# A change to a kernel

A Trainium2 kernel in raw Bass. Each change is traced through the code before it is run; then its result is given, and at the end why.

## The inputs

From the reference program:

~~~python
D_MODEL = 1024
BATCH = 1
SEQ = 512
DEPTH = 2
DEC_BATCH = 8
DEC_SEQ = 8
PAST_LEN = 4096
PAGE_SIZE = 128
N_MIXERS = 2
N_MLSTM = (DEPTH + 1) // 2
N_S5 = DEPTH // 2
M_HEADS = 8
QK_DIM = D_MODEL // 2
V_DIM = D_MODEL
DK = QK_DIM // M_HEADS
DV = V_DIM // M_HEADS
MLSTM_CHUNK = 64
IN_COLS = 2 * QK_DIM + 2 * V_DIM + 2 * M_HEADS
S5_GROUP = 16
S5_GROUPS = D_MODEL // S5_GROUP
S5_STATE = 64
DT_MIN = 0.001
DT_MAX = 0.1
D_FF = 4 * D_MODEL
EPS = 1e-6
kernel_name = "mlstm_s5_hybrid_decode_step"
~~~

The reference program's inputs, by name, type and shape:

~~~text
x_prompt: float32 [1, 512, 1024]
x_sample: float32 [8, 8, 1024]
state_mlstm_C: float32 [1, 8, 8, 64, 128]
state_mlstm_n: float32 [1, 8, 8, 64]
state_mlstm_m: float32 [1, 8, 8]
state_s5_re: float32 [1, 8, 64, 64]
state_s5_im: float32 [1, 8, 64, 64]
norm_mix_g: float32 [2, 1024]
norm_ffn_g: float32 [2, 1024]
norm_final_g: float32 [1024]
mlstm_w_in: float32 [1, 1024, 3088]
mlstm_b_i: float32 [1, 8]
mlstm_b_f: float32 [1, 8]
mlstm_head_norm_g: float32 [1, 1024]
mlstm_w_out: float32 [1, 1024, 1024]
s5_lambda_re: float32 [1, 64, 64]
s5_lambda_im: float32 [1, 64, 64]
s5_log_dt: float32 [1, 64]
s5_b_re: float32 [1, 64, 64, 16]
s5_b_im: float32 [1, 64, 64, 16]
s5_c_re: float32 [1, 64, 16, 64]
s5_c_im: float32 [1, 64, 16, 64]
s5_d: float32 [1, 1024]
s5_w_glu: float32 [1, 1024, 2048]
ffn_w_up: float32 [2, 1024, 4096]
ffn_w_down: float32 [2, 4096, 1024]
~~~

## The kernel

This version passes the check below. Parts that the changes do not touch are left out, as marked.

~~~python
from contextlib import ExitStack
import numpy as np
import concourse.bass as bass
from concourse import mybir
ALU = mybir.AluOpType
ACT = mybir.ActivationFunctionType
F32 = mybir.dt.float32
F32R = mybir.dt.float32r
P = 128
D = 1024
KT = D // P
B = 8
T = 8
TS = B * T
L = 512
N = TS + L
HN = N // 2
COLS = N // T
# ... lines 19 to 26 left out
GC = 16
SP = 64
GP = G // 2
EPS = 1e-6
PAD = (T - 1) * GC
TAPS = PAD + T * GC
# ... lines 33 to 38 left out
I_GLU = 97
# ... lines 40 to 42 left out
def build(nc, x_prompt, x_sample, st_C, st_n, st_m, st_re, st_im, g_mix, g_ffn, g_fin, w_in, b_i, b_f,
          g_head, w_out, lam_re, lam_im, log_dt, b_re, b_im, c_re, c_im, s5_d, w_glu, w_up, w_down,
          y_prompt, y_sample, p_C, p_n, p_m, p_re, p_im, s_C, s_n, s_m, s_re, s_im):
    d_taps = nc.dram_tensor("d_taps", (D, TAPS), F32, kind="Internal").ap()
    d_u = nc.dram_tensor("d_u", (D, T, COLS), F32, kind="Internal").ap()
    d_y = nc.dram_tensor("d_y", (D, T, COLS), F32, kind="Internal").ap()
# ... lines 49 to 53 left out
    ctx = ExitStack()
    with ctx:
        def sb(name, shape, dt=F32, stack=None):
            return (stack or ctx).enter_context(nc.sbuf_tensor(name, shape, dt))
# ... lines 58 to 68 left out
        s5s = sb("s5s", [P, 7, GP])
        cT = sb("cT", [P, 2, GP, GC])
# ... lines 71 to 76 left out
        A_RE, A_IM, CF_RE, CF_IM, MAG8, COS8, SIN8 = range(7)
# ... lines 78 to 81 left out
        with ExitStack() as late_taps:
            late = sb("late", [P, 2, KT, N], stack=late_taps)
# ... lines 84 to 90 left out
        with ExitStack() as mixer:
            qkvo = sb("qkvo", [P, 25, N], stack=mixer)
            with ExitStack() as lam:
# ... lines 94 to 97 left out
                craw = sb("craw", [P, 2, KT, 2, SP], stack=lam)
# ... lines 99 to 102 left out
            Kblk = sb("Kblk", [TS, 2, B, DK], stack=mixer)
# ... lines 104 to 108 left out
            MB = sb("MB", [TS, B], stack=mixer)
            st5 = sb("st5", [P, 8, 5], stack=mixer)
            Is = sb("Is", [TS, E1], stack=mixer)
        with ExitStack() as s5_mem:
            EC = sb("EC", [P, GP, SP], stack=s5_mem)
            ES = sb("ES", [P, GP, SP], stack=s5_mem)
            bb = sb("bb", [P, 2, GP, GC], stack=s5_mem)
            PW = sb("PW", [P, 3, T + 1, GP], stack=s5_mem)
            CA = sb("CA", [P, 2, GP, T + 1, GC], stack=s5_mem)
# ... lines 118 to 120 left out
            h0 = sb("h0", [P, 2, B, GP], stack=s5_mem)
            with ExitStack() as ffn_mem:
# ... lines 123 to 125 left out
                braw = sb("braw", [P, 2, GP, GC], stack=ffn_mem)
                braw_row = braw[:, 1].rearrange("p g c -> p (g c)")
                dsel = braw_row[:, 96:112]
                dterm = braw[:, 0, 0:KT, :]
                ptmp = sb("ptmp", [P, 2, N], stack=ffn_mem)
            rowsel = ptmp[:, 0, 0:11 * GC]
# ... lines 132 to 139 stand in the diff
            with ExitStack() as glu_mem:
                gbuf = sb("gbuf", [P, N], stack=glu_mem)
                sbuf = sb("sbuf", [P, N], stack=glu_mem)
                tb2 = sb("tb2", [P, N], stack=glu_mem)
                ys = sb("ys", [TS, D], stack=glu_mem)
        E = qkvo[:, 16 - KT:16, :].rearrange("p a n -> p (a n)")[:, 0:2688].rearrange("p (s n) -> p s n", s=2)
# ... lines 146 to 148 left out
            Vtok = sb("Vtok", [P, 5, H, E1], stack=att)
            Ktok = sb("Ktok", [P, 5, 4, P], stack=att)
            Cst = sb("Cst", [P, 2, 4, E1], stack=att)
        with ExitStack() as s5_a:
            U2 = sb("U2", [P, G, COLS], stack=s5_a)
# ... lines 154 to 164 stand in the diff
            ktap = sb("ktap", [P, KT, TAPS], stack=taps_mem)
        with ExitStack() as fin_mem:
            xf = sb("xf", [P, KT, N], stack=fin_mem)
            ybuf = sb("ybuf", [P, NB, D], stack=fin_mem)
        finished = [ys] + [ybuf[:, i] for i in range(NB)]
        ps = ctx.enter_context(nc.psum_tensor("ps", [P, 8, 512], F32))
# ... lines 171 to 178 left out
        def sems(names):
            return [ctx.enter_context(nc.semaphore(n)) for n in names.split()]
        (x_in, vec_in, lam_in, craw_in, nrow_in, gate_in, b_in, st5_in) = sems(
            "x_in vec_in lam_in craw_in nrow_in gate_in b_in st5_in")
        (dve_step, act_step, pool_step) = sems(
            "dve_step act_step pool_step")
        (const_done, xt_done, x_ready, vec_pe, vec_ready, lam_pe, lam_act, lam_dve, craw_pe, craw_ready) = sems(
            "const_done xt_done x_ready vec_pe vec_ready lam_pe lam_act lam_dve craw_pe craw_ready")
        (whi_done, w_ready, slab_done) = sems(
            "whi_done w_ready slab_done")
        (sq_done, sq0_done, sq7_done, acc_done, xhi_done, xg_ready, stat_done, rms_done, R_ready) = sems(
            "sq_done sq0_done sq7_done acc_done xhi_done xg_ready stat_done rms_done R_ready")
        (scaled, squared, hhi_done, hid_ready) = sems(
            "scaled squared hhi_done hid_ready")
        (gate_pe, gate_act, am_ready, q4_clear, q4_ready, m_ready, dec_rhs, tk_pe, ex_ready) = sems(
            "gate_pe gate_act am_ready q4_clear q4_ready m_ready dec_rhs tk_pe ex_ready")
        (att_const, kv_done, kv_act, kv_dve, osig_act, osig_ready, us_done, us_arg, us_exp, es_ready) = sems(
            "att_const kv_done kv_act kv_dve osig_act osig_ready us_done us_arg us_exp es_ready")
        (u_done, s_done, exp_done, p_done, p_masked) = sems(
            "u_done s_done exp_done p_done p_masked")
        (qblk_ready, ncol_ready, pv_done, ot_act, ot_ready, ssq_done, ms_ready, rstd_ready, htok_ready,
         ht_done, hf_ready) = sems(
            "qblk_ready ncol_ready pv_done ot_act ot_ready ssq_done ms_ready rstd_ready htok_ready ht_done "
            "hf_ready")
        (kws_ready, upa_done, upb_done, cb_done, c_new, n_pe, n_rows) = sems(
            "kws_ready upa_done upb_done cb_done c_new n_pe n_rows")
        (bb_done, pool_pre, taps_done, kt_act, taps_set, taps_out, h0_act) = sems(
# ... lines 206 to 220 stand in the diff
            def link(self, ins):
                self.n += 1
                ins.then_inc(self.own, 1)
                self.eng.wait_ge(self.own, self.n)
        def load_slab(sp, base, j, src):
            s = base % 2
            if base >= 2:
                sp.wait_ge(w_ready, base - 1 + 2 * j)
            sp.dma_start(raw[:, s], src).then_inc(raw_in[s], 16)
        def split_hi(act, base, j):
            s = base % 2
            if base >= 2:
                act.wait_ge(slab_done, base - 1 + 2 * j)
            act.wait_ge(raw_in[s], 16 * (base // 2 + 1) + 16 * j)
            nc.scalar.activation(whi[:, s], raw[:, s], ACT.Copy).then_inc(whi_done, 1)
        def split_lo(dve, base, j):
            s = base % 2
            dve.wait_ge(whi_done, base + 1 + 2 * j)
            nc.vector.tensor_tensor(wlo[:, s], raw[:, s], whi[:, s].bitcast(F32),
                                    ALU.subtract).then_inc(w_ready, 1)
        def product(pe, base, j, rhs, ready=None, ks=range(KT)):
            s = base % 2
            hi, lo = rhs
            if 0 in ks:
                pe.wait_ge(w_ready, base + 1 + 2 * j)
                if base >= 2:
                    pe.wait_ge(ps_free[s], base // 2 + j)
# ... lines 248 to 255 left out
            if KT - 1 in ks:
                last.then_inc(slab_done, 1)
# ... lines 258 to 267 left out
        def inv_rms(dve, n):
            dve.wait_ge(rms_done, n + 1)
            nc.vector.reciprocal(R[:], R[:]).then_inc(R_ready, 1)
# ... lines 271 to 275 left out
        X_SLABS = {1: (I_OUT, 1), 2: (I_FFN[0] + 56, 1), 3: (I_GLU + 1, 2), 4: (I_FFN[1] + 56, 1)}
        def wait_x(eng, stage, q, j=0):
            if stage == 0:
                eng.wait_ge(x_ready, q + 1)
            else:
                base, step = X_SLABS[stage]
                base += step * q
                eng.wait_ge(ps_free[base % 2], base // 2 + 1 + step * j)
# ... lines 284 to 288 left out
        def prep_lo(dve, k, n, v):
            dve.wait_ge(xhi_done, KT * n + 1 + k)
            nc.vector.scalar_tensor_tensor(tile(xg_lo, k), tile(x, k), gain(v, k), tile(xg_hi, k).bitcast(F32),
                                           ALU.mult, ALU.subtract).then_inc(xg_ready, 1)
        sq0 = (sqb[:], qkvo[:, 23])
        ACC0 = (0, 8, 16, 23, 31, 38)
        def square_sums(pool, stage):
# ... lines 296 to 299 left out
            for k in range(1, ACC0[stage + 1] - n0):
# ... lines 301 to 305 left out
                    sq = sqb[:]
                else:
                    pool.wait_ge(sq0_done, k)
                    sq = sq0[k % 2]
                nc.gpsimd.tensor_tensor(acc[:], acc[:], sq, ALU.add).then_inc(acc_done, 1)
# ... lines 311 to 317 stand in the diff
        OFF = [0, 512, 1024, 896]
        block = ctx.enter_context(nc.Block())
        @block.sync
        def _(sp):
            sp.dma_start(xtok[0:TS, 0, :], x_sample.rearrange("b t d -> (b t) d")).then_inc(x_in, 16)
# ... lines 323 to 330 left out
            with nc.allow_non_contiguous_dma(reason="80 numbers"):
                sp.dma_start(gs[:, M0:M0 + B], st_m[0].rearrange("b h -> h b")).then_inc(gate_in, 16)
                sp.dma_start(gs[:, BI:BI + 1], b_i.rearrange("a h -> h a")).then_inc(gate_in, 16)
                sp.dma_start(gs[:, BF:BF + 1], b_f.rearrange("a h -> h a")).then_inc(gate_in, 16)
            for ri, a in enumerate((c_re, c_im)):
                for dup in range(2):
                    sp.dma_start(craw[:, ri, :, dup, :],
# ... lines 338 to 347 left out
            def load_state(h):
                s = h % 2
                if h < 2:
                    sp.wait_ge(slab_done, 25)
                else:
                    sp.wait_ge(c_out[s], 16 * 3 * (h // 2))
                for b2 in range(2):
                    sp.dma_start(Cst[b2 * DK:(b2 + 1) * DK, s, :, 0:DV],
                                 st_C[0, b2::2, h].rearrange("b d e -> d b e")).then_inc(c_in[s], 16)
# ... lines 357 to 359 left out
            with nc.allow_non_contiguous_dma(reason="72 numbers"):
                sp.dma_start(s_m[0].rearrange("b h -> h b"), gs[:, MPT:MPT + B]).then_inc(out_done, 16)
                sp.dma_start(p_m[0].rearrange("b h -> h b"), gs[:, MPT + B:MPT + B + 1]).then_inc(out_done, 16)
            for h in range(H):
                s = h % 2
                sp.wait_ge(c_new, h + 1)
                for b2 in range(2):
                    sp.dma_start(s_C[0, b2::2, h].rearrange("b d e -> d b e"),
                                 Cst[b2 * DK:(b2 + 1) * DK, s, :, 0:DV]).then_inc(c_out[s], 16)
                sp.dma_start(p_C[0, 0, h], CP[:, s, :]).then_inc(c_out[s], 16)
# ... lines 370 to 399 left out
            for s in range(2):
                sp.wait_ge(c_out[s], 16 * 3 * 4)
            for ri, a in enumerate((b_re, b_im)):
                for g2 in range(2):
                    sp.dma_start(braw[g2 * SP:(g2 + 1) * SP, ri],
                                 a[0].rearrange("(a b) p c -> b p a c", b=2)[g2]).then_inc(b_in, 16)
            for hf in range(2):
                for ri, a in enumerate((st_re, st_im)):
                    sp.dma_start(srow[:, 2 * ri + hf, :],
# ... lines 409 to 415 stand in the diff
                                 d_u.rearrange("(g c) t b -> t c g b", c=GC)[T - 1 - i, :, g]).then_inc(u2_in[half], 16)
            for k in range(KT):
                if k < 6:
# ... lines 419 to 425 stand in the diff
                sp.dma_start(d_u[k * P:(k + 1) * P].rearrange("p t b -> p (t b)"), unat[:, k]).then_inc(u_out, 16)
# ... lines 427 to 445 stand in the diff
                for k in groups[n]:
                    if k >= 2:
                        sp.wait_ge(gel_done, k - 1)
                    if k == 1:
                        sp.wait_ge(r2_pe, 1)
# ... lines 451 to 458 stand in the diff
                    sp.dma_start(d_y[first * P:(last + 1) * P].rearrange("(g c) t b -> t c g b", c=GC)[i],
                                 U2[i * GC:(i + 1) * GC, 8 * first:8 * last + 8, :]).then_inc(y2_out[n % 2], 16)
                fetch_y(n)
            for i in range(2):
                load_slab(sp, I_GLU + 2 + i, 0, slab_glu[:, :, P + D * (1 - i):2 * P + D * (1 - i)])
            sp.wait_ge(ssend_rows, 1)
            for hf in range(2):
                for ri, a in enumerate((s_re, s_im)):
                    sp.dma_start(a[0].rearrange("b (a g) p -> (b a) (g p)", g=2)[hf * P:(hf + 1) * P],
                                 srow[:, 2 * ri + hf, :]).then_inc(out_done, 16)
            for ri, a in enumerate((p_re, p_im)):
                sp.dma_start(a[0, 0].rearrange("(a g) p -> a (g p)", g=2), prow[ri * GP:(ri + 1) * GP, :]).then_inc(out_done, 16)
            with sp.Fori(0, 6) as j:
                for i in range(2):
                    load_slab(sp, I_GLU + 4 + i, j, slab_glu[:, :, bass.ds(2 * P + D * (1 - i) + j * P, P)])
# ... lines 474 to 481 left out
            sp.wait_ge(c_out[0], 16 * 3 * 4)
            sp.wait_ge(c_out[1], 16 * 3 * 4)
        @block.gpsimd
        def _(pool):
# ... lines 486 to 506 left out
            own.link(nc.gpsimd.affine_select(out=MB[:], in_=MB[:], compare_op=ALU.is_ge, fill=0.0, base=0,
                                             pattern=[[-T, B]], channel_multiplier=1))
            own.link(nc.gpsimd.affine_select(out=MB[:], in_=MB[:], compare_op=ALU.is_ge, fill=0.0, base=T - 1,
                                             pattern=[[T, B]], channel_multiplier=-1))
            own.link(nc.gpsimd.tensor_copy(Msk[:].rearrange("s (b t) -> s b t", b=B),
                                           MB[:].unsqueeze(2).to_broadcast([TS, B, T])))
            nc.gpsimd.affine_select(out=Msk[:], in_=Msk[:], compare_op=ALU.is_ge, fill=0.0, base=0,
                                    pattern=[[1, TS]], channel_multiplier=-1).then_inc(att_const, 1)
            pool.wait_ge(slab_done, 25)
            nc.gpsimd.memset(Vtok[:, :, :, DV:E1], 1.0).then_inc(att_const, 1)
            pool.wait_ge(osig_act, 1)
            for h in range(H):
                nc.gpsimd.tensor_scalar(qkvo[:, 16 + h], qkvo[:, 16 + h], 1.0, 0.5, ALU.add, ALU.mult).then_inc(osig_ready, 1)
# ... lines 520 to 527 left out
            def n_column(h):
                pool.wait_ge(c_in[h % 2], 32 * (h // 2 + 1))
# ... lines 530 to 532 left out
            nc.gpsimd.tensor_tensor(es, es, Msk[:].unsqueeze(1).to_broadcast([TS, H, TS]), ALU.mult).then_inc(es_ready, 1)
# ... lines 534 to 545 left out
            def keys(h):
# ... lines 547 to 549 left out
                kc = slice(h % 2 * DK, (h % 2 + 1) * DK)
                own.link(nc.gpsimd.tensor_tensor(Kws[0:TS, s, 0, :], Ktok[0:TS, 0, h // 2, kc],
                                                 EX[0:TS, 0, h:h + 1].to_broadcast([TS, DK]), ALU.mult))
                own.link(nc.gpsimd.tensor_tensor(Kws[:, s, 1:5, :], Ktok[:, 1:5, h // 2, kc],
                                                 EX[:, 1:5, h:h + 1].to_broadcast([P, NB, DK]), ALU.mult))
                nc.gpsimd.tensor_tensor(Kblk[:, s], Kws[0:TS, s, 0, :].unsqueeze(1).to_broadcast([TS, B, DK]),
                                        MB[:].unsqueeze(2).to_broadcast([TS, B, DK]), ALU.mult).then_inc(kws_ready, 1)
# ... lines 557 to 583 left out
            for s in range(2):
                pool.wait_ge(c_out[s], 16 * 3 * 4)
# ... lines 586 to 625 left out
            pool.wait_ge(slab_done, I_FFN[0] + 56)
# ... lines 627 to 633 left out
            def gains(k):
# ... lines 635 to 640 left out
                if k:
                    pool.wait_ge(gs_ready, k)
                if k >= 2:
                    pool.wait_ge(gt_done, k - 1)
# ... lines 645 to 649 left out
                t(im, im, tmp, ALU.add).then_inc(gs_ready, 1)
# ... lines 651 to 654 left out
            nc.gpsimd.tensor_tensor(own_tap, own_tap, dterm, ALU.add).then_inc(taps_set, 1)
            gains(1)
            own.link(nc.gpsimd.memset(rowsel, 0.0))
            nc.gpsimd.memset(rowsel[:, 7 * GC:8 * GC], 1.0).then_inc(row_sel, 1)
# ... lines 659 to 661 left out
            nc.gpsimd.memset(rho[:], 0.0).then_inc(s5_set, 1)
            for k in range(2, KT):
                gains(k)
            pool.wait_ge(h_ready, KT)
            pool.wait_ge(gt_done, KT)
            pool.wait_ge(gs_ready, KT)
# ... lines 668 to 680 left out
        def _(act):
# ... lines 682 to 720 left out
            nc.scalar.activation(gs[:, DEC:DEC + B], gs[:, DEC:DEC + B], ACT.Exp).then_inc(gate_act, 1)
# ... lines 722 to 732 left out
            nc.scalar.activation(dcy[DK:P], ps[DK:P, 6, 0:64].rearrange("p (h b c) -> p h b c", h=H, c=2)[:, :, :, 1],
                                 ACT.Copy).then_inc(ex_ready, 1)
            act.wait_ge(ps_free[0], 12)
            act.wait_ge(ps_free[1], 11)
# ... lines 737 to 739 left out
            act.wait_ge(ps_free[1], 12)
            act.wait_ge(ps_free[0], 13)
            nc.scalar.activation(qkvo[:, 22:24, :], qkvo[:, 22:24, :], ACT.Tanh, scale=0.5).then_inc(osig_act, 1)
            for i in range(0, 12, 2):
                act.wait_ge(kv_done, i + 1)
                r = 2 * (i % 4)
                if i < 4:
                    nc.scalar.activation(Ktok[:, 1:5, i, :], ps[:, r, :].rearrange("p (i c) -> p i c", i=NB), ACT.Copy)
                    nc.scalar.activation(Ktok[0:TS, 0, i, :], ps[0:TS, r + 1, 0:P], ACT.Copy).then_inc(kv_act, 1)
                else:
                    nc.scalar.activation(Vtok[:, 1:5, i - 4, 0:DV], ps[:, r, :].rearrange("p (i c) -> p i c", i=NB), ACT.Copy)
                    nc.scalar.activation(Vtok[0:TS, 0, i - 4, 0:DV], ps[0:TS, r + 1, 0:P], ACT.Copy).then_inc(kv_act, 1)
# ... lines 752 to 760 left out
            def head_hi(h):
                act.wait_ge(hf_ready, h + 1)
                nc.scalar.activation(hid_hi[:, h], qkvo[:, 16 + h], ACT.Copy).then_inc(hhi_done, 1)
# ... lines 764 to 766 left out
            for h in range(H + 1):
# ... lines 768 to 776 left out
                if h < H:
# ... lines 778 to 780 left out
                    nc.scalar.activation(OT[:, 1:4, :], ps[:, 4, 0:3 * E1].rearrange("p (i c) -> p i c", i=3), ACT.Copy)
                    nc.scalar.activation(OT[:, 4, :], ps[:, 5, 0:E1], ACT.Copy)
                    nc.scalar.activation(Is[:], ps[0:TS, 5, 2 * E1:3 * E1], ACT.Copy, scale=EX[0:TS, 0, 64 + h:65 + h]).then_inc(ot_act, 1)
# ... lines 784 to 786 left out
            nc.scalar.activation(TK[0:32, 0, :], ps[0:32, 6, 256:384], ACT.Copy)
            nc.scalar.activation(TK[0:H, 1, 0:DK], ps[0:H, 7, 0:DK], ACT.Copy).then_inc(n_rows, 1)
# ... lines 789 to 792 left out
            def up_act(base, j, e, n, first=False):
                s = base % 2
                act.wait_ge(slab_done, base + 1 + 2 * j)
                nc.scalar.activation(halves(rbuf[:]), slab_ps(s), ACT.Relu).then_inc(ps_free[s], 1)
# ... lines 797 to 803 left out
            def gains_out(k):
                s = k % 2
                act.wait_ge(gt_done, k + 1)
                if k >= 2:
                    act.wait_ge(v_done, k - 1)
                elif k == 0:
                    act.wait_ge(u_out, 16 * 4)
                nc.scalar.activation(GT[:, s].rearrange("p (r q) c -> p r (q c)", r=2), ps[:, GB[k]:GB[k] + 2, :],
                                     ACT.Copy).then_inc(gt_ready, 1)
            def ffn_act(l):
                up, down = I_FFN[l], I_FFN[l] + 8
                def tile_up(base, j, e, k, first=False):
                    up_act(base, j, e, l, first)
                    nc.scalar.activation(tile(hid_hi, k), qbuf[:], ACT.Copy).then_inc(hhi_done, 1)
# ... lines 818 to 829 left out
                if l == 0:
# ... lines 831 to 833 left out
                    nc.scalar.activation(h0[:].rearrange("p r b g -> p (r b g)"), ps[:, 4, :], ACT.Copy).then_inc(h0_act, 1)
                    for r in range(2):
                        nc.scalar.activation(ktap[:, 4 * r:4 * r + 4, PAD:TAPS], ps[:, 6 + r, :].rearrange("p (k c) -> p k c", k=4),
                                             ACT.Copy).then_inc(kt_act, 1)
# ... lines 838 to 846 left out
            for s in range(2):
                act.wait_ge(c_out[s], 16 * 3 * 4)
            ffn_act(0)
            def gelu(k):
                act.wait_ge(yn_in[k % 2], 16 * (k // 2 + 1))
# ... lines 852 to 873 stand in the diff
            with act.Fori(0, 4) as j:
                for q in range(2):
                    base = I_GLU + 2 * q
                    split_hi(act, base + 2, 2 * j)
                    act.wait_ge(slab_done, base + 1 + 4 * j)
                    act.wait_ge(ps_free[0], I_GLU // 2 + 1 + q + 2 * j)
                    nc.scalar.activation(halves(gbuf[:]), slab_ps(1), ACT.Tanh, scale=0.5).then_inc(ps_free[1], 1)
# ... lines 881 to 890 left out
            for i in range(5):
                n = TS if i == 0 else P
                act.wait_ge(yt_done, i + 1)
                nc.scalar.activation(finished[i][:, 0:512], ps[0:n, YB[i], :], ACT.Copy, scale=fin[0:n, i:i + 1]).then_inc(y_act, 1)
        @block.vector
        def _(dve):
# ... lines 897 to 900 left out
            dtb = dt2[:, 1, :].unsqueeze(2).to_broadcast([GP, 2, SP])
# ... lines 902 to 906 left out
            for r, shift in ((7, 0.0), (8, 0.25)):
                own.link(V.tensor_scalar(t6, lidt, 1.0 / (2 * np.pi), shift, ALU.mult, ALU.add))
                own.link(V.tensor_scalar(t6, t6, MAGIC, None, ALU.add))
                own.link(V.tensor_scalar(t6, t6, -MAGIC, None, ALU.add))
                own.link(V.scalar_tensor_tensor(lg[:, r, :], t6, -TWO_PI_HI, lidt, ALU.mult, ALU.add))
                own.link(V.scalar_tensor_tensor(lg[:, r, :], t6, -TWO_PI_LO, lg[:, r, :], ALU.mult, ALU.add))
            own.link(V.tensor_scalar(lg[:, 8, :], lg[:, 8, :], float(np.pi / 2), None, ALU.add))
# ... lines 914 to 928 left out
            def scale_in(base, j, t):
                s = base % 2
                dve.wait_ge(slab_done, base + 1 + 2 * j)
                V.tensor_tensor(halves(tile(qkvo, t)), slab_ps(s), halves(R[:]), ALU.mult).then_inc(ps_free[s], 1)
# ... lines 933 to 945 left out
            V.tensor_scalar(halves(gw[:, LI, :]), ps[0:8, 4:6, 0:HN], gs[:, BI:BI + 1], None, ALU.add)
            dve.wait_ge(gate_act, 1)
            own.link(V.tensor_scalar(halves(gw[:, LF, :]), ps[0:8, 6:8, 0:HN], gs[:, BF:BF + 1], 0.0, ALU.add, ALU.min))
            own.link(V.tensor_tensor(gw[:, LF, :], gw[:, LF, :], gw[:, GT1, :], ALU.subtract))
            dve.wait_ge(am_ready, 1)
            own.link(V.tensor_tensor_scan(gw[:, BC, :], gw[:, AM, :], gw[:, LF, :], 0.0, ALU.mult, ALU.add))
            first = slice(0, TS + 1, T)
            own.link(V.tensor_tensor(gw[:, GT2, 0:9], gw[:, LF, first], gs[:, M0:M0 + 9], ALU.add))
# ... lines 954 to 956 left out
            own.link(V.tensor_tensor_scan(gw[:, MM, :], gw[:, LF, :], gw[:, GT1, :], 0.0, ALU.add, ALU.max))
# ... lines 958 to 961 left out
            V.tensor_copy(gs[:, MPT:MPT + B], gw[:, MM, T - 1:TS:T])
            V.tensor_copy(gs[:, MPT + B:MPT + B + 1], gw[:, MM, N - 1:N])
            own.link(V.tensor_tensor(u, gw[:, BC, :], gw[:, MM, :], ALU.subtract))
            own.link(V.tensor_tensor(Q4[0:8, :], gw[:, LI, :], gw[:, BC, :], ALU.subtract))
            own.link(V.tensor_tensor(gw[:, GT2, 0:TS].rearrange("h (b t) -> h b t", b=B),
                                     Q4[0:8, 0:TS].rearrange("h (b t) -> h b t", b=B),
                                     u[:, T - 1:TS:T].unsqueeze(2).to_broadcast([8, B, T]), ALU.add))
            own.link(V.tensor_scalar(gw[:, GT2, TS:N], Q4[0:8, TS:N], u[:, N - 1:N], None, ALU.add))
            V.tensor_copy(Q4[32:40, :], gw[:, GT2, :])
            V.tensor_scalar(Q4[64:72, :], gw[:, MM, :], -1.0, None, ALU.mult)
            own.link(V.tensor_tensor(gw[:, GT1, 0:TS].rearrange("h (b t) -> h b t", b=B),
                                     u[:, 0:TS].rearrange("h (b t) -> h b t", b=B),
                                     gs[:, M0:M0 + B].unsqueeze(2).to_broadcast([8, B, T]), ALU.add))
            V.tensor_tensor(gs[:, DEC:DEC + B], u[:, T - 1:TS:T], gs[:, M0:M0 + B], ALU.add).then_inc(m_ready, 1)
            V.tensor_copy(Q4[96:104, 0:TS], gw[:, GT1, 0:TS]).then_inc(q4_ready, 1)
            def c_columns(ri):
                dve.wait_ge(craw_pe, ri + 1)
                for g2 in range(2):
                    hf = slice(g2 * SP, (g2 + 1) * SP)
                    last = V.tensor_copy(cT[hf, ri], ps[hf, 6:8, :].rearrange("p b (q g c) -> p (b q) g c", g=2, c=GC)[:, :, g2, :])
# ... lines 982 to 1014 left out
            V.tensor_copy(s5s[:].rearrange("p v k -> p (v k)"), ps[:, 5, 0:224]).then_inc(craw_ready, 1)
# ... lines 1016 to 1020 left out
            V.tensor_tensor(gw[:, LF, 0:64].rearrange("k (h b) -> k h b", h=H),
                            ident[0:8, 0:8].unsqueeze(2).to_broadcast([8, H, B]),
                            gs[:, DEC:DEC + B].unsqueeze(1).to_broadcast([8, H, B]), ALU.mult).then_inc(dec_rhs, 1)
# ... lines 1024 to 1038 left out
            def weights(h):
# ... lines 1040 to 1042 left out
                flat = ps[:].rearrange("p b c -> p (b c)")
# ... lines 1044 to 1046 left out
            def decayed(h, b4, new):
                c = Cst[:, h % 2, b4, :]
                return V.scalar_tensor_tensor(c, c, dcy[:, h, b4:b4 + 1], new, ALU.mult, ALU.add)
# ... lines 1050 to 1056 left out
            def states_b(h):
                dve.wait_ge(upb_done, h + 1)
                if h >= 2:
                    dve.wait_ge(c_out[h % 2], 16 * 3 * (h // 2))
# ... lines 1061 to 1070 left out
            def gated_lo(h):
                dve.wait_ge(hhi_done, h + 1)
                V.tensor_tensor(hid_lo[:, h], qkvo[:, 16 + h], hid_hi[:, h].bitcast(F32), ALU.subtract).then_inc(hid_ready, 1)
            dve.wait_ge(us_done, 1)
            V.tensor_tensor(Es.rearrange("s (h t) -> s h t", h=H), ps[0:TS, 7, :].rearrange("s (h t) -> s h t", h=H),
                            TK[0:TS, 0, 0:H].unsqueeze(2).to_broadcast([TS, H, TS]), ALU.add).then_inc(us_arg, 1)
# ... lines 1077 to 1080 left out
            def head_norm(h):
                own.link(V.scalar_tensor_tensor(st5[:, 0, :], OT[:, :, DV], -1.0, OT[:, :, DV], ALU.mult, ALU.max))
                own.link(V.tensor_tensor(st5[:, 0, :], st5[:, 0, :], EX[:, :, 32 + h], ALU.max))
                own.link(V.reciprocal(st5[:, 1, :], st5[:, 0, :]))
# ... lines 1085 to 1087 left out
                V.tensor_scalar(st5[:, 4, :], st5[:, 3, :], 1.0 / DV, EPS, ALU.mult, ALU.add).then_inc(ms_ready, 1)
            def normed(h):
                dve.wait_ge(rstd_ready, h + 1)
                own.link(V.tensor_tensor(st5[:, 7, :], st5[:, 5, :], st5[:, 1, :], ALU.mult))
                V.tensor_tensor(Htok[:], OT[:, :, 0:DV], st5[:, 7, :].unsqueeze(2).to_broadcast([P, 5, DV]),
                                ALU.mult).then_inc(htok_ready, 1)
            for h in range(H + 1):
# ... lines 1095 to 1104 left out
                if h < H:
                    dve.wait_ge(ot_act, h + 1)
                    V.tensor_tensor(OT[0:TS, 0, :], ps[0:TS, 5, E1:2 * E1], Is[:], ALU.add).then_inc(ot_ready, 1)
# ... lines 1108 to 1110 left out
            def add_down(base, j, m):
                s = base % 2
                dve.wait_ge(slab_done, base + 1 + 2 * j)
                V.tensor_tensor(halves(tile(x, m)), halves(tile(x, m)), slab_ps(s), ALU.add).then_inc(ps_free[s], 1)
# ... lines 1115 to 1119 left out
            def ffn_dve(l):
                up, down = I_FFN[l], I_FFN[l] + 8
                def tile_up(base, j, e, k, first=False):
# ... lines 1123 to 1126 left out
                    dve.wait_ge(ps_free[s], base // 2 + 1 + j)
# ... lines 1128 to 1131 left out
                    V.tensor_tensor(tile(hid_lo, k), qbuf[:], tile(hid_hi, k).bitcast(F32),
                                    ALU.subtract).then_inc(hid_ready, 1)
# ... lines 1134 to 1146 left out
                if l == 0:
                    for k in range(KT):
# ... lines 1149 to 1152 left out
                        if k == 0:
                            dve.wait_ge(slab_done, down + 48)
                        V.tensor_scalar(steps(unat[:, k]), blocks(x[:, k]), gain(V_MIX1, k), None, ALU.mult).then_inc(u_ready, 1)
                        split_lo(dve, down + 50 + k, 0)
                    return
                with dve.Fori(0, 3) as j:
                    for q in range(2):
                        add_down(down + 48 + q, j, 2 * j + q)
                        split_lo(dve, down + 50 + q, j)
                for q in range(2):
# ... lines 1163 to 1208 stand in the diff
                if i < KT:
                    states(i)
                if i + 2 < KT:
                    normalised(i + 2)
                for k in GELU_LOS.get(i, ()):
                    gelu_lo(k)
            with dve.Fori(0, 4) as j:
                for q in range(2):
                    base = I_GLU + 2 * q
                    split_lo(dve, base + 2, 2 * j)
                    dve.wait_ge(ps_free[1], base // 2 + 1 + 2 * j)
                    V.tensor_scalar(sbuf[:], gbuf[:], 1.0, 0.5, ALU.add, ALU.mult).then_inc(sig_done, 1)
                    split_lo(dve, base + 3, 2 * j)
                    dve.wait_ge(sig_done, 1 + q + 2 * j)
                    dve.wait_ge(slab_done, base + 2 + 4 * j)
# ... lines 1224 to 1226 left out
                    V.tensor_tensor(tile(x, k), tile(x, k), tb2[:], ALU.add).then_inc(ps_free[0], 1)
# ... lines 1228 to 1231 left out
            V.reciprocal(fin[0:TS, 0:1], fin[0:TS, 0:1])
            V.reciprocal(fin[:, 1:5], fin[:, 1:5]).then_inc(fin_ready, 1)
# ... lines 1234 to 1239 left out
        def _(pe):
# ... lines 1241 to 1273 left out
            def c_turn(ri):
                for k in range(KT):
                    last = nc.tensor.transpose(ps[:, 6 + k // 4, k % 4 * P:(k % 4 + 1) * P],
                                               craw[:, ri, k].rearrange("p a b -> p (a b)"), ident[:])
# ... lines 1278 to 1301 left out
            pe.wait_ge(ps_free[0], 13)
            pe.wait_ge(ps_free[1], 12)
# ... lines 1304 to 1409 left out
            def taps():
                pe.wait_ge(bb_done, 1)
                for k in range(KT):
                    for q in range(4):
                        g = 4 * k + q
                        for ri in range(2):
                            last = nc.tensor.matmul(ps[32 * q:32 * q + 32, 6 + k // 4, k % 4 * P:(k % 4 + 1) * P],
                                                    bblk[:, ri, g].rearrange("p a c -> p (a c)"),
                                                    CA[:, ri, g, 0:T, :].rearrange("p j c -> p (j c)"),
                                                    start=(ri == 0), stop=(ri == 1))
                pe.wait_ge(st5_in, 64)
                for i in range(4):
                    last = nc.tensor.transpose(ps[:, 4, i * P:(i + 1) * P], srow[:, i, :], ident[:])
                last.then_inc(taps_done, 1)
            def gains_turn(k):
# ... lines 1425 to 1432 stand in the diff
                last.then_inc(gt_done, 1)
            def ffn_pe(l):
                up, down = I_FFN[l], I_FFN[l] + 8
                product(pe, up, 0, xg, (xg_ready, KT * (1 + l)))
                stats(pe, 1 + 2 * l)
# ... lines 1438 to 1458 left out
            def block_sums(k):
                s = k % 2
                pe.wait_ge(gt_ready, k + 1)
                if k:
                    pe.wait_ge(h_ready, k)
                pe.wait_ge(un_ready, k + 1)
                for q in range(4):
                    for g2 in range(2):
                        hf = slice(g2 * SP, (g2 + 1) * SP)
                        for ri in range(2):
                            last = nc.tensor.matmul(ps[hf, 4 + ri, q * COLS:(q + 1) * COLS], GT[:, s, 4 * ri + q, hf],
                                                    U2[:, 8 * k + 2 * q + g2, :], start=True, stop=True)
                last.then_inc(v_done, 1)
# ... lines 1472 to 1481 stand in the diff
                    o = [ps[:, 6 + g2, q * COLS:(q + 1) * COLS] for g2 in range(2)]
                    for g2 in range(2):
                        nc.tensor.matmul(o[g2], taps_of[k][:, 2 * q + g2, :], U2[:, 8 * k + 2 * q + g2, :], start=True, stop=False)
                    for ri in range(2):
                        for g2 in range(2):
                            st = slice(g2 * SP, (g2 + 1) * SP)
                            last = nc.tensor.matmul(o[g2], CA[st, ri, 4 * k + q, 1:T + 1, :].rearrange("p j c -> p (j c)"),
                                                    Hst[st, s, ri, q, 0:COLS], start=False, stop=(ri == 1))
                last.then_inc(sy_done, 1)
            pe.wait_ge(ps_free[0], I_GLU // 2 + 1)
            pe.wait_ge(ps_free[1], I_GLU // 2)
# ... lines 1493 to 1495 left out
            pe.wait_ge(gt_ready, 1)
            for i in range(T):
                hf, c = slice(i // 4 * 64, i // 4 * 64 + 64), (7 - i % 4) * GC
                for a in (acc, R):
                    last = nc.tensor.matmul(ps[hf, 6, 0:COLS], rowsel[:, c:c + 64], a[:, T - 1 - i::T],
                                            start=(i % 4 == 0 and a is acc), stop=(i % 4 == 3 and a is R))
            last.then_inc(r2_pe, 1)
            gains_turn(1)
# ... lines 1504 to 1516 stand in the diff
            for ks in (range(KT - 1), (KT - 1,)):
                for i in range(2):
                    product(pe, I_GLU + i, 0, hid, (hid_ready, HID0[1] - KT), ks)
            with pe.Fori(0, 7) as j:
                for q in range(2):
                    product(pe, I_GLU + 2 + q, j, hid)
# ... lines 1523 to 1533 left out
            pe.wait_ge(ps_free[0], N_SLABS // 2 + 1)
            pe.wait_ge(ps_free[1], N_SLABS // 2)
            for i in range(5):
                cols = slice(0, TS) if i == 0 else slice(TS + (i - 1) * P, TS + i * P)
# ... lines 1538 to 1548 left out
_OUTS = [(1, L, D), (B, T, D), (1, 1, H, DK, DV), (1, 1, H, DK), (1, 1, H), (1, 1, G, SP), (1, 1, G, SP),
         (1, B, H, DK, DV), (1, B, H, DK), (1, B, H), (1, B, G, SP), (1, B, G, SP)]
# ... lines 1551 to 1564 left out
~~~

## The check

Each version is built for the chip and then run in the instruction-level simulator with its race detector on. The run must end, and the outputs must be finite and agree with the reference within bounds. A version can fail by a data race, a semaphore race, a deadlock, NaN or inf, wrong values, a read of memory that it has not written, or a refusal by the build. The simulator fills memory that was never written with NaN and refuses most reads of bytes that still belong to an earlier tile.

## Change 1, to the kernel above

~~~diff
--- before.py
+++ after.py
@@ -132,8 +132,8 @@
             with ExitStack() as s5_run:
                 GS = sb("GS", [P, 2, 4, T * GC], stack=s5_run)
                 gtmp = sb("gtmp", [P, 4, T * GC], stack=s5_run)
-                rot = sb("rot", [P, 4, 4, SP], stack=s5_run)
-                rho = sb("rho", [P, 4, SP], stack=s5_run)
+                rot = sb("rot", [P, 2, 4, SP], stack=s5_run)
+                rho = sb("rho", [P, 2, 4, SP], stack=s5_run)
                 Hst = sb("Hst", [P, 2, 2, 4, COLS + 1], stack=s5_run)
                 hP = sb("hP", [P, 2, GP], stack=s5_run)
                 R2 = sb("R2", [P, COLS], stack=s5_run)
@@ -154,11 +154,10 @@
             with ExitStack() as un_mem:
                 unat = sb("unat", [P, KT, N], stack=un_mem)
             GT = sb("GT", [P, 2, 8, P], stack=s5_a)
-            MT = sb("MT", [P, 2, 8, P], stack=s5_a)
             hN = sb("hN", [P, 2, B, GP], stack=s5_a)
         yn, yv = (sqb[:], R[:]), acc
-        taps_of = [MT[:, k % 2] for k in range(KT - 2)] + [
-            late[:, i, KT - 2:KT].rearrange("p a n -> p (a n)")[:, 0:8 * P].rearrange("p (g m) -> p g m", g=8) for i in range(2)]
+        taps_of = [late[:, k % 2, k - k % 2:k - k % 2 + 2].rearrange("p a n -> p (a n)")[:, 0:8 * P]
+                   .rearrange("p (g m) -> p g m", g=8) for k in range(KT)]
         gains_by = (GS[:], cT[:].rearrange("p r (q j) c -> p r q (j c)", q=4))
         with ExitStack() as taps_mem:
             bblk = sb("bblk", [P, 2, GP, 2, GC], stack=taps_mem)
@@ -206,15 +205,16 @@
             "bb_done pool_pre taps_done kt_act taps_set taps_out h0_act")
         (u_ready, u_out, row_sel, r2_pe, r2_act, r2_ready, un_ready) = sems(
             "u_ready u_out row_sel r2_pe r2_act r2_ready un_ready")
-        (s5_set, gs_ready, gt_done, gt_ready, v_done, h_ready, hst_ready, sy_done, yev_ready, gel_done) = sems(
-            "s5_set gs_ready gt_done gt_ready v_done h_ready hst_ready sy_done yev_ready gel_done")
+        (s5_set, gs_ready, gt_done, gt_ready, v_done, h_ready, cols_ready, hst_ready, sy_done, yev_ready, gel_done) = sems(
+            "s5_set gs_ready gt_done gt_ready v_done h_ready cols_ready hst_ready sy_done yev_ready gel_done")
         (ssend_pe, ssend_rows, sig_done, glu_done) = sems(
             "ssend_pe ssend_rows sig_done glu_done")
         (fin_pe, fin_act, fin_ready, xf_ready, yt_done, y_act, y_dve, y_out, out_done) = sems(
             "fin_pe fin_act fin_ready xf_ready yt_done y_act y_dve y_out out_done")
-        raw_in, ps_free, c_in, c_out, u2_in, mt_in, late_in, yn_in, y2_out = (
+        raw_in, ps_free, c_in, c_out, u2_in, yn_in, y2_out = (
             [ctx.enter_context(nc.semaphore(f"{n}{s}")) for s in range(2)]
-            for n in ("raw_in", "ps_free", "c_in", "c_out", "u2_in", "mt_in", "late_in", "yn_in", "y2_out"))
+            for n in ("raw_in", "ps_free", "c_in", "c_out", "u2_in", "yn_in", "y2_out"))
+        mt_in = [ctx.enter_context(nc.semaphore(f"mt_in{k}")) for k in range(KT)]
         class Steps:
             def __init__(self, eng, own):
                 self.eng, self.own, self.n = eng, own, 0
@@ -311,7 +311,9 @@
         def last_squares(dve, stage):
             wait_x(dve, stage, KT - 1)
             nc.vector.tensor_tensor(R[:], x[:, KT - 1], x[:, KT - 1], ALU.mult).then_inc(sq7_done, 1)
-        GB = (6, 2, 0, 2, 0, 2, 0, 2)
+        GB = (6, 2, 2, 2, 2, 2, 2, 2)
+        A2, B2 = (ps[:, b].rearrange("p (r q c) -> p r q c", r=2, q=4) for b in range(2))
+        R2P = ps[:, 7, 4 * COLS:5 * COLS]
         GELUS = {4: (0,), 5: (1,), 6: (2,), 7: (3, 4), 8: (5,), 9: (6,), 10: (7,)}
         GELU_LOS = {4: (0,), 5: (1,), 7: (2, 3, 4), 8: (5,), 9: (6,), 10: (7,)}
         YB = (0, 2, 6, 0, 2)
@@ -409,7 +411,7 @@
                                  a[0].rearrange("b (a g) p -> (b a) (g p)", g=2)[hf * P:(hf + 1) * P]).then_inc(st5_in, 16)
             ffn_loads(0)
             def load_u(half):
-                sp.wait_ge(u_out, 16 * 4 * (half + 1))
+                sp.wait_ge(u_out, 16 * (KT if half else 5))
                 g = slice(half * G // 2, (half + 1) * G // 2)
                 for i in range(T):
                     sp.dma_start(U2[i * GC:(i + 1) * GC, g, :],
@@ -419,7 +421,7 @@
                     load_slab(sp, I_FFN[0] + 58 + k, 0, slab_down[0][:, FF - 1, :, (k + 2) * P:(k + 3) * P])
                 else:
                     load_slab(sp, I_GLU + k - 6, 0, slab_glu[:, :, D * (7 - k):D * (7 - k) + P])
-                if k == 4:
+                if k == 5:
                     sp.wait_ge(taps_out, 16)
                     load_u(0)
                 sp.wait_ge(u_ready, k + 1)
@@ -427,19 +429,16 @@
                 if k == 3:
                     sp.wait_ge(taps_set, 1)
                     sp.dma_start(d_taps.rearrange("(k p) c -> p k c", p=P), ktap[:]).then_inc(taps_out, 16)
-            load_u(1)
             def load_taps(k):
-                s = k % 2
-                if 2 <= k < KT - 2:
-                    sp.wait_ge(sy_done, k - 1)
                 for i in range(T):
                     sp.dma_start(taps_of[k][i * GC:(i + 1) * GC],
-                                 d_taps[k * P:(k + 1) * P, i * GC:i * GC + P].rearrange("(g c) m -> c g m", c=GC)).then_inc(mt_in[s] if k < KT - 2 else late_in[s], 16)
+                                 d_taps[k * P:(k + 1) * P, i * GC:i * GC + P].rearrange("(g c) m -> c g m", c=GC)).then_inc(mt_in[k], 16)
+            sp.wait_ge(slab_done, I_GLU)
             load_taps(0)
             load_taps(1)
-            sp.wait_ge(slab_done, I_GLU)
-            load_taps(KT - 2)
-            load_taps(KT - 1)
+            load_u(1)
+            load_taps(2)
+            load_taps(3)
             groups = ((0, 1), (2, 3), (4,), (5,), (6,), (7,))
             def fetch_y(n):
                 sp.wait_ge(y2_out[n % 2], 16 * T * (n // 2 + 1))
@@ -451,8 +450,8 @@
                     sp.dma_start(yn[k % 2], d_y[k * P:(k + 1) * P].rearrange("p t b -> p (t b)")).then_inc(yn_in[k % 2], 16)
             for n, group in enumerate(groups):
                 for k in group:
-                    if k + 2 < KT - 2:
-                        load_taps(k + 2)
+                    if k + 4 < KT:
+                        load_taps(k + 4)
                 first, last = group[0], group[-1]
                 sp.wait_ge(yev_ready, last + 1)
                 for i in range(T):
@@ -852,22 +851,41 @@
                 act.wait_ge(hid_ready, HID0[1] - KT + k)
                 nc.scalar.activation(blocks(yv[:]), steps(yn[k % 2]), ACT.Gelu_apprx_tanh).then_inc(gel_done, 1)
                 act.wait_ge(gel_done, k + 1)
-                if k >= KT - 2:
-                    act.wait_ge(sy_done, KT)
+                act.wait_ge(sy_done, k - k % 2 + 1)
                 nc.scalar.activation(hid_hi[:, k], yv[:], ACT.Copy).then_inc(hhi_done, 1)
             act.wait_ge(r2_pe, 1)
             nc.scalar.activation(R2[:], ps[:, 6, 0:COLS], ACT.Sqrt, bias=eps[:, 0:1], scale=1.0 / D).then_inc(r2_act, 1)
+            def columns(k):
+                g, s = slice(4 * k, 4 * k + 4), k % 2
+                if k >= 2:
+                    act.wait_ge(hst_ready, k - 1)
+                    nc.scalar.activation(hP[:, :, 4 * k - 8:4 * k - 4], Hst[:, s, :, :, COLS], ACT.Copy)
+                nc.scalar.activation(rho[:, s, :, 1:SP], s5s[:, MAG8, g].unsqueeze(2).to_broadcast([P, 4, SP - 1]), ACT.Copy)
+                if k >= 2:
+                    act.wait_ge(sy_done, k - 1)
+                nc.scalar.activation(Hst[:, s, :, :, 0:B], h0[:, :, :, g].rearrange("p r b g -> p r g b"),
+                                     ACT.Copy).then_inc(cols_ready, 1)
+            act.wait_ge(s5_set, 1)
+            columns(0)
+            columns(1)
             for i in range(KT + 3):
                 if i + 1 < KT:
                     gains_out(i + 1)
                 if 0 <= i - 1 < KT:
                     k = i - 1
                     act.wait_ge(sy_done, k + 1)
+                    if k + 2 < KT:
+                        columns(k + 2)
                     nc.scalar.activation(U2[:, 8 * k:8 * k + 8, :].rearrange("p (q a) b -> p a q b", a=2),
                                          ps[:, 6:8, 0:4 * COLS].rearrange("p a (q b) -> p a q b", q=4),
                                          ACT.Copy).then_inc(yev_ready, 1)
                 for k in GELUS.get(i, ()):
                     gelu(k)
+                if i == KT:
+                    act.wait_ge(hst_ready, KT)
+                    for k in range(KT - 2, KT):
+                        last = nc.scalar.activation(hP[:, :, 4 * k:4 * k + 4], Hst[:, k % 2, :, :, COLS], ACT.Copy)
+                    last.then_inc(cols_ready, 1)
             act.wait_ge(ssend_pe, 1)
             nc.scalar.activation(srow[:].rearrange("p a b -> p (a b)"), ps[:, 4, :], ACT.Copy)
             nc.scalar.activation(prow[:], ps[0:2 * GP, 5, 0:P], ACT.Copy).then_inc(ssend_rows, 1)
@@ -1163,46 +1181,42 @@
                     add_down(down + 54 + q, 0, 6 + q)
             ffn_dve(0)
             dve.wait_ge(r2_act, 1)
-            V.reciprocal(R2[:], R2[:]).then_inc(r2_ready, 1)
+            V.reciprocal(R2P, R2[:]).then_inc(r2_ready, 1)
             dve.wait_ge(r2_ready, 1)
             def normalised(k):
                 dve.wait_ge(u2_in[k // 4], 16 * T)
                 u = U2[:, 8 * k:8 * k + 8, :]
-                V.tensor_tensor(u, u, R2[:].unsqueeze(1).to_broadcast([P, 8, COLS]), ALU.mult).then_inc(un_ready, 1)
+                V.tensor_tensor(u, u, R2P.unsqueeze(1).to_broadcast([P, 8, COLS]), ALU.mult).then_inc(un_ready, 1)
             normalised(0)
             normalised(1)
             def states(k):
                 g, s = slice(4 * k, 4 * k + 4), k % 2
-                c, sn = EC[:, g], ES[:, g]
-                vr, vi = (ps[:, 4 + ri, 0:4 * COLS].rearrange("p (q c) -> p q c", q=4)[:, :, B:COLS] for ri in range(2))
-                v0 = ps[:, 4:6, 0:4 * COLS].rearrange("p r (q c) -> p r q c", q=4)[:, :, :, 0:B]
-                V.tensor_copy(rho[:, :, 1:SP], s5s[:, MAG8, g].unsqueeze(2).to_broadcast([P, 4, SP - 1]))
+                c, sn = (e[:, g].unsqueeze(1).to_broadcast([P, 2, 4, SP]) for e in (EC, ES))
+                v = ps[:, 4:6, 0:4 * COLS].rearrange("p r (q c) -> p r q c", q=4)
+                flat = lambda ap: ap.rearrange("p q c -> p (q c)")
                 dve.wait_ge(v_done, k + 1)
-                V.tensor_tensor(rot[:, 0], vr, c, ALU.mult)
-                V.tensor_tensor(rot[:, 1], vi, sn, ALU.mult)
-                V.tensor_tensor(rot[:, 2], vi, c, ALU.mult)
-                V.tensor_tensor(rot[:, 3], vr, sn, ALU.mult)
+                if k:
+                    dve.wait_ge(hst_ready, k)
+                V.tensor_tensor(rot[:], v[:, :, :, B:COLS], c, ALU.mult)
+                V.tensor_tensor(A2, v[:, :, :, B:COLS], sn, ALU.mult)
                 if k == 0:
                     dve.wait_ge(u_out, 16 * KT)
-                own.link(V.tensor_copy(hN[:, :, :, g].rearrange("p r b g -> p r g b"), v0))
-                V.tensor_tensor(rot[:, 0], rot[:, 0], rot[:, 1], ALU.add)
-                V.tensor_tensor(rot[:, 2], rot[:, 2], rot[:, 3], ALU.subtract).then_inc(h_ready, 1)
+                V.tensor_copy(hN[:, :, :, g].rearrange("p r b g -> p r g b"), v[:, :, :, 0:B]).then_inc(h_ready, 1)
                 dve.wait_ge(h_ready, k + 1)
-                flat = lambda ap: ap.rearrange("p q c -> p (q c)")
-                V.tensor_tensor_scan(flat(rot[:, 1]), flat(rho[:]), flat(rot[:, 0]), 0.0, ALU.mult, ALU.add)
-                own.link(V.tensor_tensor_scan(flat(rot[:, 3]), flat(rho[:]), flat(rot[:, 2]), 0.0, ALU.mult, ALU.add))
-                V.tensor_tensor(rot[:, 0], rot[:, 1], c, ALU.mult)
-                V.tensor_tensor(rot[:, 2], rot[:, 3], sn, ALU.mult)
-                V.tensor_tensor(rot[:, 1], rot[:, 1], sn, ALU.mult)
-                own.link(V.tensor_tensor(rot[:, 3], rot[:, 3], c, ALU.mult))
+                V.tensor_tensor(B2[:, 0], rot[:, 0], A2[:, 1], ALU.add)
+                own.link(V.tensor_tensor(B2[:, 1], rot[:, 1], A2[:, 0], ALU.subtract))
+                dve.wait_ge(cols_ready, k + 1)
+                V.tensor_tensor_scan(flat(A2[:, 0]), flat(rho[:, s]), flat(B2[:, 0]), 0.0, ALU.mult, ALU.add)
+                own.link(V.tensor_tensor_scan(flat(A2[:, 1]), flat(rho[:, s]), flat(B2[:, 1]), 0.0, ALU.mult, ALU.add))
+                V.tensor_tensor(rot[:], A2, c, ALU.mult)
+                own.link(V.tensor_tensor(B2, A2, sn, ALU.mult))
                 if k >= 2:
                     dve.wait_ge(sy_done, k - 1)
-                V.tensor_tensor(Hst[:, s, 0, :, B + 1:], rot[:, 0], rot[:, 2], ALU.subtract)
-                V.tensor_tensor(Hst[:, s, 1, :, B + 1:], rot[:, 1], rot[:, 3], ALU.add)
-                own.link(V.tensor_copy(Hst[:, s, :, :, 0:B], h0[:, :, :, g].rearrange("p r b g -> p r g b")))
-                V.tensor_copy(hP[:, :, g], Hst[:, s, :, :, COLS]).then_inc(hst_ready, 1)
+                V.tensor_tensor(Hst[:, s, 0, :, B + 1:], rot[:, 0], B2[:, 1], ALU.subtract)
+                V.tensor_tensor(Hst[:, s, 1, :, B + 1:], rot[:, 1], B2[:, 0], ALU.add).then_inc(hst_ready, 1)
             def gelu_lo(k):
                 dve.wait_ge(hhi_done, HID0[1] - KT + 1 + k)
+                dve.wait_ge(sy_done, k - k % 2 + 2)
                 V.tensor_tensor(hid_lo[:, k], yv[:], hid_hi[:, k].bitcast(F32), ALU.subtract).then_inc(hid_ready, 1)
             dve.wait_ge(s5_set, 1)
             for i in range(KT + 3):
@@ -1425,8 +1439,8 @@
                 pe.wait_ge(gs_ready, k + 1)
                 if k == 0:
                     pe.wait_ge(kt_act, 2)
-                elif k >= 3:
-                    pe.wait_ge(gt_ready, k - 1)
+                elif k >= 2:
+                    pe.wait_ge(gt_ready, k)
                 for ri in range(2):
                     for q in range(4):
                         last = nc.tensor.transpose(ps[:, GB[k] + ri, q * P:(q + 1) * P], gains_by[k % 2][:, ri, q, :], ident[:])
@@ -1472,10 +1486,8 @@
             def answers(k):
                 s = k % 2
                 pe.wait_ge(hst_ready, k + 1)
-                if k < KT - 2:
-                    pe.wait_ge(mt_in[s], 16 * T * (k // 2 + 1))
-                else:
-                    pe.wait_ge(late_in[s], 16 * T)
+                pe.wait_ge(cols_ready, k + 1)
+                pe.wait_ge(mt_in[k], 16 * T)
                 if k:
                     pe.wait_ge(yev_ready, k)
                 for q in range(4):
@@ -1504,13 +1516,14 @@
             pe.wait_ge(h0_act, 1)
             pe.wait_ge(r2_act, 1)
             for i in range(KT + 1):
+                if i < KT:
+                    block_sums(i)
                 if 0 < i < KT - 1:
                     gains_turn(i + 1)
-                if i < KT:
-                    block_sums(i)
                 if i:
                     answers(i - 1)
             pe.wait_ge(pool_pre, 1)
+            pe.wait_ge(cols_ready, KT + 1)
             for i in range(4):
                 nc.tensor.transpose(ps[:, 4, i * P:(i + 1) * P], hN[:, i // 2].rearrange("p b g -> p (b g)")[:, i % 2 * P:(i % 2 + 1) * P], ident[:])
             nc.tensor.transpose(ps[0:2 * GP, 5, 0:P], hP[:].rearrange("p r g -> p (r g)"), ident[:]).then_inc(ssend_pe, 1)
~~~

### Trace

**1. Hunks in order.**
- `rot` goes to [P,2,4,SP] and `rho` to [P,2,4,SP]. `MT` goes, so `hN` moves down. `taps_of[k]` becomes eight windows of `late`.
- Semaphores: `cols_ready` is new, `mt_in` becomes one per k, `late_in` goes.
- `GB` becomes (6,2,2,...). `A2` is PSUM bank 0, `B2` bank 1, `R2P` bank 7 columns 288:360.
- Sync queue: `load_u(0)` moves to k==5 with `u_out` 80, and tap loads are reordered.
- ACT: gelu waits change; `columns(k)` takes over `rho`, the `h0` columns and `hP`.
- DVE: `states` is rewritten through PSUM, `normalised` reads `R2P`, and `gelu_lo` waits for `sy_done`.
- PE: `gains_turn` wait, `answers` waits, loop order, and a final wait `cols_ready` 9.

**2. Space.** `rot` loses 512 words, `rho` gains 256 and `MT` loses 2048, so there is no growth.

**3. Tap windows.** Each is 1024 words inside two rows of 576 (1152), so it fits. k=0 takes `late[:,0,0:2]`, k=1 `late[:,1,0:2]`, and k=7 `late[:,1,6:8]`. All eight are disjoint. Loads follow `sp.wait_ge(slab_done, I_GLU)`. Does gelu overwrite a live window? Lines 84 to 90 are left out; if `hid_hi` and `hid_lo` lie over `late[:,0]` and `late[:,1]`, then `hid_hi[:,k]` touches the even window of the pair, guarded by `sy_done` k-k%2+1, and `hid_lo[:,k]` the odd one, guarded by k-k%2+2. For k=5 these are 5 and 6, which are right. Each `mt_in[k]` receives 8 DMAs, 128 in all, and the wait is `16 * T`. That closes.

**4. `u_out`.** `load_u(0)` at k=5 has seen DMAs 0 to 4 issued and waits for 80, the exact total; it needs rows 0 to 3. ACT keeps `act.wait_ge(u_out, 16 * 4)` in `gains_out(0)`. Before, DMA 4 followed the Sync wait for 64; now DMA 4 is issued without it. Can DMA 4's increments meet 64 while one of 0 to 3 is unfinished? On the Sync queue alone, yes, and `GT` lies over `unat` rows 0 to 3. But the call of `gains_out(0)` is left out. If it follows `split_hi` of slab 97 or 98, loaded at k=6 and 7 after the wait for 80, ACT already knows all five are complete. The printed lines do not settle this.

**5. `states` arithmetic.** `rot` = (vr·c, vi·c) and `A2` = (vr·s, vi·s). `B2[:,0]` = vr·c + vi·s and `B2[:,1]` = vi·c − vr·s, as before. The scans give gr and gi in `A2`. Then `rot` = (gr·c, gi·c) and `B2` = (gr·s, gi·s). Real is `rot[:,0] - B2[:,1]` and imaginary `rot[:,1] + B2[:,0]`, the old values. `rho[...,0]` stays zero from the memset, resetting the scan at each q.

**6. Operand legality.** The Trainium skill's PSUM page allows a VectorE instruction one tensor input from PSUM. The products take v or A2 with SBUF factors; the sums take `rot` with one of A2 or B2; each scan takes SBUF `rho` with `B2`; `normalised` takes SBUF `u` with `R2P`. Each has one, and all PSUM writes are fp32. Patterns have at most three free dims.

**7. DVE ordering.** `rot` and `A2` are written before the `h_ready` increment, and DVE waits for k+1. `own.link` follows the second B2 sum, the second scan and the `B2` product. The next round's write of `rot` waits for `hst_ready` k. PE reuses banks 4 and 5 after `h_ready` k, whose increment sits on the last reader. That closes.

**8. `columns`.** At k=2, ACT waits for `hst_ready` 1, copies `hP` 0:4, writes `rho[:,0]`, waits for `sy_done` 1, and writes the `Hst` columns. DVE waits for `cols_ready` 3 before the k=2 scan. At k=7 the waits are `hst_ready` 6 and `sy_done` 6. Eight columns plus the i==8 block give 9, matching PE. `hP` 24:32 is written there after `hst_ready` 8.

**9. Deadlock.** i=1: `block_sums(1)` needs `gt_ready` 2 from ACT i=0; `gains_turn(2)` needs the same; `answers(0)` needs `hst_ready` 1. Middle: gelu(3) at ACT i=7 needs `gelu_lo(2)` at DVE i=7, after states(7). That needs `cols_ready` 8 (ACT i=6), `gt_ready` 8 (ACT i=6) and `yev_ready` 5 through answers(5) (ACT i=6 or earlier). gelu_lo(4) needs `sy_done` 6, from answers(5). Last: gelu_lo(7) needs `sy_done` 8, from answers(7), with `yev_ready` 7. Taps 6 and 7 are issued in group 1, before its wait for `yev_ready` 4. No cycle appears.

**10. Gain banks.** `gains_turn(k)` for k>=2 waits for `gt_ready` k, so the last copy out of banks 2 and 3 is complete. Bank 0 and 1 serve only DVE until the GLU products, which PE issues after `hst_ready` 8.

**11. Bank 7.** `V.reciprocal(R2P, R2[:])` writes it after `r2_act`. `normalised` reads it: `V.tensor_tensor(u, u, R2P.unsqueeze(1)...)`. `answers` writes `ps[:, 6 + g2, q * COLS:...]`, bank 7 columns 0:288 for g2=1. Bytes are disjoint, and `start=True` clears bits and not data, so R2P's values survive. Are the accesses ordered?
- DVE at i=0: states(0) raises `hst_ready` to 1, then normalised(2) reads bank 7.
- PE at i=1: `block_sums(1)` waits for `un_ready` 2, which covers normalised(1) only. answers(0) waits for `hst_ready` 1, `cols_ready` 1 and `mt_in[0]`, then writes bank 7.
- Neither holds for the other: `un_ready` 3 is first waited for in `block_sums(2)`, after answers(0).
The same holds at i=3 (normalised(5), answers(3)) and up to normalised(7), answers(5). The skill's PSUM page makes TensorE write against VectorE read on one bank and quadrant a `PSUM_COLLISION`, disjoint columns included, with wrong reads. normalised covers 576 elements per partition and starts just as `hst_ready` frees PE, so overlap is likely. Before, R2 was in SBUF and had no such access.

**12. ACT beside it.** The `yev_ready` copy reads bank 7 columns 0:288 and is unordered with later normalised reads, another pair of engines on that bank.

**13. Weighing.** Arithmetic, counts and progress hold. The `u_out` question depends on unseen placement. The bank 7 pair is unordered on every printed path and is repeated in six trips. The forecast is a PSUM bank conflict reported at the first answers/normalised pair; the remaining doubt is whether the detector judges PSUM by bank or only by bytes, in which case the version would pass.

Verdict before the run: it fails with a data race (chance of passing: 42 in 100).

### Result

The version failed with a data race.

~~~text
PsumBankConflict: PSUM bank conflict (core 0): PE WRITE(ps) and the earlier DVE READ(ps) both use PSUM bank 7, partitions 0-31, and nothing orders them: the earlier instruction is DVE instruction #541 and engine PE is only synchronized with DVE instructions through #540.
Prior Instruction I-3375 : DVE TensorTensor wait:S[u2_in0]>=128 out=[dt.float32@U2_set+1152:[[4608, 128], [1, 576]]] in=[dt.float32@U2_set+1152:[[4608, 128], [1, 576]], dt.float32@ps_set+3872:[[4096, 128], [0, 8], [1, 72]]] op=AluOpType.mult  update:S[un_ready]++1
Current Instruction I-6529 :  PE Matmult out=[dt.float32@ps_set+3584:[[4096, 128], [1, 72]]] in=[dt.float32@U2_set+72:[[4608, 128], [1, 72]], dt.float32@late_set+128:[[9216, 128], [1, 128]]] start_tensor_calc=True stop_tensor_calc=False tile_size=(128, 128) tile_position=(0, 0) 
~~~

## Trying a fix

Step 11 found it: `R2P` at `ps_set+3872` is read by DVE #541, normalised(2), beside I-6529, the first PE write of answers(0) at `ps_set+3584`. PE knows DVE through #540. Returning only the scale to SBUF `R2` also removes the ACT pairing of step 12.

~~~diff
--- before.py
+++ after.py
@@ -314,5 +314,4 @@
         GB = (6, 2, 2, 2, 2, 2, 2, 2)
         A2, B2 = (ps[:, b].rearrange("p (r q c) -> p r q c", r=2, q=4) for b in range(2))
-        R2P = ps[:, 7, 4 * COLS:5 * COLS]
         GELUS = {4: (0,), 5: (1,), 6: (2,), 7: (3, 4), 8: (5,), 9: (6,), 10: (7,)}
         GELU_LOS = {4: (0,), 5: (1,), 7: (2, 3, 4), 8: (5,), 9: (6,), 10: (7,)}
@@ -1182,10 +1181,10 @@
             ffn_dve(0)
             dve.wait_ge(r2_act, 1)
-            V.reciprocal(R2P, R2[:]).then_inc(r2_ready, 1)
+            V.reciprocal(R2[:], R2[:]).then_inc(r2_ready, 1)
             dve.wait_ge(r2_ready, 1)
             def normalised(k):
                 dve.wait_ge(u2_in[k // 4], 16 * T)
                 u = U2[:, 8 * k:8 * k + 8, :]
-                V.tensor_tensor(u, u, R2P.unsqueeze(1).to_broadcast([P, 8, COLS]), ALU.mult).then_inc(un_ready, 1)
+                V.tensor_tensor(u, u, R2[:].unsqueeze(1).to_broadcast([P, 8, COLS]), ALU.mult).then_inc(un_ready, 1)
             normalised(0)
             normalised(1)
~~~

DVE no longer reads bank 7 in normalised, so neither `answers` nor the `yev_ready` copy has a DVE partner there. `R2` is still allocated, and `r2_ready` orders its in-place reciprocal before use. No count or space changes. The remaining risk is a fault first shown in later trips: the windows of `late` under gelu, or progress between the `cols_ready` and `sy_done` waits. These recount cleanly, so a pass is likely. Chance of passing: 85 in 100.

The patched version passed the check.

The pass confirms that no bank conflict remains in the simulator and that the later trips, not reached before, also run to correct values; the patched version was not run on a chip. The patch cures the fault: `normalised` leaves PSUM and no wait is added. It gives up one part of the change, the scale in PSUM, so `normalised` has two SBUF inputs again. `A2`, `B2` and `columns` stay. With the scale left in bank 7, waits would have to order each `normalised` against the writes of `answers` and the `yev_ready` copies.

## Why change 1 failed

Two engines on one PSUM bank and quadrant need an order, whichever columns they touch; the message and the Trainium skill's PSUM page both put it so. Before the change `R2` lay in SBUF, where `normalised` could run beside `answers` without sharing a bank, so the same order of instructions was safe.

On a chip (not run) an overlap would raise `PSUM_COLLISION` and spoil reads, by that page.

The trace in hindsight. The forecast was right, by the real cause. Step 11 decided it, with the exact pair and the missing wait. Its count holds: i=0 to 5 gives six trips.

The result settles the doubt in step 13: the detector judges by bank. Step 12's second pair, the ACT copy beside `normalised`, is not in the message; the patched version lacks it, since `normalised` no longer reads bank 7.

Step 4 rested on left-out lines; the patched version keeps those `u_out` waits, so only the simulator clears them. Step 3's overlay of `hid_hi` and `hid_lo` was assumed. Step 10's claim on the GLU banks rests on left-out lines too.

To carry over. When an operand moves from SBUF into spare columns of a PSUM bank, list every access of other engines to that bank and quadrant, and find the wait that orders each against every read and write of the operand, columns disregarded.
